# A change to a kernel

A Trainium2 kernel in Tile. Each change is traced through the code before it is run; then its result is given, and at the end why.

## The inputs

From the reference program:

~~~python
D_MODEL = 1024
BATCH = 1
SEQ = 256
DEPTH = 1
CHUNK = 64
Q_BLOCK = 128
HEAD_DIM = 64
D_MIX = D_MODEL
SB_HEADS = 8
SB_WIDTH = SB_HEADS * HEAD_DIM
RW_WIDTH = D_MIX - SB_WIDTH
RW_HEADS = RW_WIDTH // HEAD_DIM
DECAY_LORA = 64
AAA_LORA = 64
GATE_LORA = 128
RW_PROJ = 3 * RW_WIDTH + DECAY_LORA + AAA_LORA + GATE_LORA
PROJ_WIDTH = 3 * SB_WIDTH + RW_PROJ
D_FF = 2816
FFN_HALF = 0.5
RMS_EPS = 1e-6
LNX_EPS = 64e-5
GRID_W = 64
CTX_LEN = 256
EPS = 1e-6
N_HEADS = 8
HEAD_DIM_2 = D_MODEL // 16
QK_W = N_HEADS * 2 * HEAD_DIM_2
V_W = N_HEADS * 2 * HEAD_DIM_2
ATTN_SCALE = HEAD_DIM_2 ** -0.5
ROT_FREQS = HEAD_DIM_2 // 4
ROPE_BASE = 10000.0
LAMBDA_STD = 0.1
F_GROUPS = 4
F_GROUP_DIM = D_MODEL // 8
F_W = F_GROUPS * F_GROUP_DIM
Q_OFF = 0
K_OFF = Q_OFF + QK_W
V_OFF = K_OFF + QK_W
F_OFF = V_OFF + V_W
GA_OFF = F_OFF + F_W
GF_OFF = GA_OFF + D_MODEL
PROJ_W = GF_OFF + D_MODEL
N_GROUPS = 4
EXPERTS_PER_GROUP = 4
N_EXPERTS = N_GROUPS * EXPERTS_PER_GROUP
def setup_inputs(seed=0):
    out = dict(first_inputs(seed))
    for name, value in second_inputs(seed + 1).items():
        if name != "x":
            out[name + "_2"] = value
    return out
def setup_inputs(seed=0):
    import zlib
    import numpy as np
    out = dict(_drawn_inputs(seed))
    spreads = {}
    factors = {'sb_q_norm': 3.624,
     'sb_k_norm': 3.914,
     'rw_w2': 5.597,
     'rw_a0': 3.681,
     'rw_k_k': 4.615,
     'rw_k_a': 3.308,
     'rw_ln_w': 3.91,
     'rw_ln_b': 8.0,
     'norm_ffn2': 3.319,
     'b_mod_2': 3.524,
     'norm1_g_2': 8.0,
     'norm2_g_2': 6.545,
     'lam_q1_2': 64.0,
     'lam_k1_2': 64.0,
     'lam_q2_2': 5.192,
     'lam_k2_2': 4.702,
     'subln_g_2': 8.0,
     'b_router_group_2': 8.0,
     'b_router_expert_2': 8.0,
     'final_g_2': 8.106}
    for name, (base, spread) in spreads.items():
        noise = np.random.default_rng([zlib.crc32(name.encode()), seed]).standard_normal(out[name].shape)
        drawn = base * np.exp(spread * noise) if base else spread * noise
        out[name] = __import__('jax').numpy.asarray(drawn.astype(out[name].dtype))
    for name, factor in factors.items():
        out[name] = (out[name] * factor).astype(out[name].dtype)
    return out
~~~

## The kernel

This version passes the check below. Parts that the changes do not touch are left out, as marked.

~~~python
import itertools
import math
from contextlib import ExitStack
import numpy as np
import concourse.bass as bass
import concourse.tile as tile
from concourse import mybir
F32 = mybir.dt.float32
F32R = mybir.dt.float32r
I32 = mybir.dt.int32
AF = mybir.ActivationFunctionType
OP = mybir.AluOpType
AX = mybir.AxisListType
PSUM = bass.MemoryType.PSUM
T, D, FF = 256, 1024, 2816
EPS = 1e-6
KAP = math.exp(-0.5)
BIG = 1024.0
# ... lines 19 to 27 left out
def constants():
# ... lines 29 to 40 left out
    hs = np.zeros((128, 4, 8), np.float32)
# ... lines 42 to 64 left out
    for cc in (c1, c):
        off, parts, o = {}, [], 0
        for k, v in cc.items():
# ... lines 68 to 70 left out
            parts.append(v)
        out.append((np.ascontiguousarray(np.concatenate(parts, 1)), off))
    return out
(CST1, OFF1), (CST2, OFF2) = constants()
CFG = dict(
    w={"c": 21.4, "z": 6.45, "t": 3.54, "x": 0.93, "u": 0.77, "p": 1.74, "q": 5.56, "e": 7, "a": 3.58,
       "v": 0.58, "o": 2.14, "g": 16.23, "m0": 0.93, "m": 4.02, "ss": 1.8, "prep": 20, "nt": 27.85, "c2": 1.01,
       "od": 1.94, "gp": 8.5, "gb": 1.04, "vx": 0.63, "vu": 0.93, "ot": 2.37, "lo": 0.49, "lm": 1.64,
       "xv": 0.31, "tf": 3.04},
    hp=100, hot={"r": 100, "c": 50, "w": 100, "a": 50},
    nm=17, m1=4,
    order=("sssssssssssssssssssssssssssssssssrrssssPrrrrrrrsrrrrrVrrrrrrrrrrrvvvvvvvvvvvvrvrvrvrvGarvrvvrvarrvrr"
# ... lines 83 to 93 stand in the diff
    nc = tc.nc
    es = ExitStack()
    with es:
        try:
            _body(tc, nc, es, I, out, dbg or {}, stop, dict(CFG, **(R or {})))
        except Stop:
            pass
def _body(tc, nc, es, I, out, dbg, stop, R):
    pool = lambda name, bufs, **k: es.enter_context(tc.tile_pool(name=name, bufs=bufs, **k))
# ... lines 103 to 108 stand in the diff
    P = {"s": "", "tag": {"a": "s", "b": "s", "p": "r", "g": "r"}, "ps": 0, "n": 0, "n2": 0, "busy": False}
    gens, prio = {}, {}
    def phase(name):
        ph.close()
        P["pool"] = ph.enter_context(tc.tile_pool(name=name, bufs=1, reuse_waits="tile"))
        P["psum"] = ph.enter_context(tc.tile_pool(name="ps" + name, bufs=1, space=PSUM, reuse_waits="tile"))
# ... lines 115 to 121 stand in the diff
        return P["pool"].tile([128, w], dt, name=name, tag="k" + t, bufs=P["b"][t])
    def t4(name, dt=F32, tag=None):
        return alloc("4", 1024, name, dt, tag)
    def t2(name, dt=F32, tag=None):
        return alloc("2", 512, name, dt, tag)
    def t1(name, dt=F32, tag=None):
        return alloc("1", 256, name, dt, tag)
    def sm(name, w=16):
        assert w <= 32
        return alloc("m", 32, name, F32, None)[:, :w]
    def pa(name):
        t = pp.tile([128, 512], F32, name=name, tag="A", bufs=4)
        return t
    def pc(name, t):
        t = P["psum"].tile([128, 1024], F32, name=name, tag=t, bufs=1)
        return t
    def grab(keep=0):
        while len(P["free"]) <= keep:
            yield True
        return P["free"].pop()
    def pc2(name, t=None):
        if t is None:
            P["n2"] += 1
            t = "CD"[P["n2"] % 2]
        if P["pairs"]:
            t = pc(name, t)
            return [t[:, 0:512], t[:, 512:1024]]
        return [P["psum"].tile([128, 512], F32, name=name, tag=f"{t}{n}", bufs=1) for n in range(2)]
    def start(key, g, off=None):
        gens[key], prio[key] = g, None if off is None else tc.cur_priority + off
    def step(key, n=None):
        s0, p0 = P["s"], tc.cur_priority
        P["s"] = key
        if prio[key] is not None:
            tc.cur_priority = prio[key]
        run(gens[key], n)
        P["s"] = s0
        if prio[key] is not None:
            prio[key] = tc.cur_priority
            tc.cur_priority = p0
    def f32(ap):
        return ap.bitcast(F32)
    def dump(name, ap):
        if name in dbg:
            nc.gpsimd.dma_start(dbg[name], ap)
    def tables(name):
        tc.keep_in_program_order(ACT.preload_act_table_set(name + "_and_others"))
    def mark(name):
        if stop == name:
            raise Stop()
    mm = PE.matmul
    def mm3(o, l, r, first, last):
# ... lines 174 to 199 stand in the diff
            low = lambda: (sub or DVE).tensor_tensor(lo, r, f32(hi), op=OP.subtract)
            if not later:
                low()
        return hi, lo, low
    def picker(hl_, n):
        per = 1024 // n
        def w(k):
            s_ = slice(n * (k % per), n * (k % per) + n)
            return hl_[k // per][0][:, s_], hl_[k // per][1][:, s_]
        return w
    def chunk(src, nk, n):
        raw = load(src, nk, n)
        return picker([split_w(raw, i) for i in range(nk * n // 1024)], n)
    def cols(w, c0, n, k0=0, nk=8):
        return chunk(w[k0 * 128:(k0 + nk) * 128, c0:c0 + n], nk, n)
    def fm256(w, c0, h, l, nk=8, wk=None, ps=None):
        wk = wk() if wk else cols(w, c0, 256, 0, nk)
        ps = pa("pj") if ps is None else ps
        for f in range(2):
            for k in range(nk):
                wh, wl = wk(k)
                s_ = slice(128 * f, 128 * f + 128)
                mm3(ps[:, 256 * f:256 * f + 256], (wh[:, s_], wl[:, s_]), (h(k), l(k)), k == 0, k == nk - 1)
        return ps
    def fm256_steps(w, c0, h, l):
        while P["busy"]:
            yield True
        P["busy"] = True
        wk = cols(w, c0, 256)
        ps = pa("pj")
        for f in range(2):
            for k in range(8):
                wh, wl = wk(k)
# ... lines 233 to 238 left out
    def proj_tm_steps(w, c0, h, l, ps):
        for kh in range(2):
# ... lines 241 to 243 left out
            wk = cols(w, c0, 512, 4 * kh, 4)
            for k in range(4):
                K = 4 * kh + k
                wh, wl = wk(k)
# ... lines 248 to 286 left out
    def proj_tm(w, c0, h, l, ps, pre=None):
        for kh in range(2):
            wk = pre[kh]() if pre else cols(w, c0, 512, 4 * kh, 4)
# ... lines 290 to 305 left out
    def down256(w, j, lh, ps, first, last, by_block=False):
        wk = chunk(w[256 * j:256 * j + 256, :], 2, 1024)
        if by_block:
            last3(wk, lambda f, b: lh(f, b), ps, first, last)
            return
        for f, b in [(f, b) for f in range(2) for b in range(len(ps))]:
            wh, wl = wk(f)
            hh, ll = lh(f, b)
            for n in range(2):
                s_ = slice(512 * n, 512 * n + 512)
                mm(ps[b][n], hh, wh[:, s_], start=first and f == 0, stop=False)
                mm(ps[b][n], hh, wl[:, s_], start=False, stop=False)
            for n in range(2):
                s_ = slice(512 * n, 512 * n + 512)
                mm(ps[b][n], ll, wh[:, s_], start=False, stop=last and f == 1)
    def yield_value(g):
        while True:
            try:
                next(g)
            except StopIteration as e:
                return e.value
    def run(g, n=None):
        k = 0
        while n is None or k < n:
            try:
                next(g)
            except StopIteration:
                return False
            k += 1
        return True
    c1 = cp.tile([128, CST1.shape[1]], F32, name="c1")
    vec = cp.tile([128, NV], F32, name="vec")
    C = lambda k: c1[:, OFF1[k][0]:OFF1[k][0] + OFF1[k][1]]
    V = lambda k, i=0, n=1: vec[:, VEC[k][0] + i:VEC[k][0] + i + n]
# ... lines 340 to 346 left out
    ones = cp.tile([128, 128], F32, name="ones")
    POOL.memset(ones, 1.0)
    ident = cp.tile([128, 128], F32, name="ident")
    POOL.affine_select(out=ident, in_=ones, pattern=[[1, 128]], compare_op=OP.is_equal, fill=0.0, base=0,
                       channel_multiplier=-1)
    H = [cp.tile([128, 1024], F32R, name=f"H{i}") for i in range(4)]
# ... lines 353 to 357 left out
    tt = DVE.tensor_tensor
    top, bot = slice(0, 64), slice(64, 128)
    halves = (top, bot)
    def rsqrt(o, ss, scale, eps, n):
        ms = sm("ms", n)
        DVE.tensor_scalar(ms, ss, scale, eps, op0=OP.mult, op1=OP.add)
# ... lines 364 to 371 left out
    def normed(xs, name):
        res, rss = [], []
        for b in range(2):
            xn, rs = t4(name), sm("rs", 1)
            mean_square(rs, xs[b], xn)
            res.append(xn)
            rss.append(rs)
        for b in range(2):
            for n in range(2):
                s_ = slice(512 * n, 512 * n + 512)
                DVE.tensor_scalar(res[b][:, s_], xs[b][:, s_], rss[b], None, op0=OP.mult)
        return res
    def hl(name, tag=None):
# ... lines 385 to 393 left out
    def trans_split(xn, sc, bias, name, tag=None):
# ... lines 395 to 410 left out
    def split2(dh, dl, src):
        ACT.activation(dh, src, AF.Copy)
        tt(dl, src, f32(dh), op=OP.subtract)
    def lead(xs, src, nk, n, sc, bias=None, evac=None, fk=0):
        h, l = hl("", "H")
        xn, rs = [t4("xn") for _ in range(2)], [sm("rs", 1) for _ in range(2)]
# ... lines 417 to 429 left out
        with tc.manual_schedule(engines={mybir.EngineType.Activation, mybir.EngineType.DVE, mybir.EngineType.Pool}):
            if evac is None:
                silu_c()
            raw, raw1 = load(src[0], nk, n, 2 if evac is None else 1), load(src[1], nk, n)
# ... lines 434 to 474 left out
    def swiglu(xs, g, wg, wu, wd, pre=None):
# ... lines 476 to 478 left out
        else:
            xn = normed(xs, "xn")
# ... lines 481 to 483 left out
        acc = [pc2("acc") for _ in range(2)]
        nch = FF // 256
        pend = None
        def down(j, hT, order=False):
            s_ = lambda f, b: slice(256 * f + 128 * b, 256 * f + 128 * b + 128)
            down256(wd, j, lambda f, b: (hT[0][:, s_(f, b)], hT[1][:, s_(f, b)]), acc, j == 0, j == nch - 1, order)
        for j in range(nch):
            if j == 2 and c1dma:
                c1dma()
            pg = fm256(wg, 256 * j, h, l, 8, w0)
            pu = fm256(wu, 256 * j, h, l, 8, w1)
            w0 = w1 = None
            hp = t2("hp")
            hT = (t2("hTh", F32R), t2("hTl", F32R))
            ACT.activation(hp, pg, AF.Silu)
            tt(hp, hp, pu, op=OP.mult)
            split2(hT[0], hT[1], hp)
            if pend:
                down(*pend)
            pend = (j, hT)
            yield
        down(*pend, True)
        def add(b, n):
            o = xs[b][:, 512 * n:512 * n + 512]
            DVE.scalar_tensor_tensor(o, acc[b][n], 0.5, o, op0=OP.mult, op1=OP.add)
        M["evac"] = add
        yield
    SC = cp.tile([128, 8, 32], F32, name="SC")
    def silu_c():
        POOL.memset(SC, 0.0)
# ... lines 514 to 519 stand in the diff
        nc.sync.dma_start(t, bass.AP(tensor=I["brow"].tensor, offset=I["brow"].offset + 2048 * (c - 1),
                                     ap=[[512, 4], [0, 32], [1, 512]]))
# ... lines 522 to 527 stand in the diff
        for n in range(2):
            mm(pg, onesr[q], hl_[n][q], start=n == 0, stop=n == 1, tile_position=(32 * j, 0))
        return pg
    w2i = I["w_in_2"]
    col = lambda t: (lambda k: t[:, k:k + 1])
    def modv(name, v, r, norm=None):
        t = cp.tile([128, 8], F32, name=name)
        src = modF[:, v // 2, :, 2 * (v % 2):2 * (v % 2) + 2, r].rearrange("p b j -> p j b")
        tv = t.rearrange("p (j b) -> p j b", j=2)
        if norm is None:
            DVE.tensor_copy(tv, src)
        else:
            DVE.tensor_scalar(tv, src, 1.0, None, op0=OP.add)
            tt(t, t, V(norm, 0, 8), op=OP.mult)
        mods[name] = t
    mod_src = lambda c, k: I["w_mod_2"][128 * k:128 * k + 128, 2048 * c:2048 * c + 2048]
    loaded, todo = {}, [(c, k) for c in range(3) for k in range(8)]
    def mod_load():
        c, k = todo.pop(0)
        loaded[c, k] = [t4("wm") for _ in range(2)]
        for n in range(2):
            nc.sync.dma_start(loaded[c, k][n], mod_src(c, k)[:, 1024 * n:1024 * n + 1024])
    def modulation():
        mrs = [cp.tile([128, 512], F32, name=f"modr{i}") for i in range(2)]
        for c in range(3):
            mr = mrs[c % 2]
            for kh in range(2):
                ps = pa("modp")
                for k in range(4 * kh, 4 * kh + 4):
                    wm = loaded.pop((c, k), None)
                    if wm is None:
                        todo.remove((c, k))
                        raw = st.tile([128, 2048], F32, name="raw", tag="raw", bufs=R["raw"])
# ... lines 561 to 571 left out
            pt = pa("modt")
# ... lines 573 to 620 left out
        ps = [pa("vcp") for _ in range(2)]
# ... lines 622 to 628 left out
    pre = lead(x, [I[n][:, 0:256] for n in ("ffn1_gate", "ffn1_up")], 8, 256, gain("n1"), fk=2)
    for i, _ in enumerate(swiglu(x, gain("n1"), I["ffn1_gate"], I["ffn1_up"], I["ffn1_down"], pre)):
# ... lines 631 to 656 left out
        return psq[c] if c in psq else (yield from fm256_steps(win, c, M["hT"], M["lT"]))
    def proj4(c0, mu0, name, xo=None):
        xo = xo or t4(name)
# ... lines 660 to 664 left out
    def rwkv():
        hT, lT = M["hT"], M["lT"]
# ... lines 667 to 670 left out
        ps = yield from win256(3072)
# ... lines 672 to 680 left out
        for dst, lh, rh, bias in ((sw, w2a[0:64], tw[0:64], "w0"), (av, w2a[64:128], xW[64:128, 0:256], "a0")):
            for jj in range(2):
# ... lines 683 to 691 left out
                yield wait("lo")
# ... lines 693 to 709 left out
        DVE.tensor_tensor_scan(cs, E1, sw, 0.0, op0=OP.mult, op1=OP.add)
        tt(sw, cs, sw, op=OP.subtract)
# ... lines 712 to 717 left out
        tt(kk, kk, sq, op=OP.mult)
# ... lines 719 to 724 left out
        tt(kf, kf, xK, op=OP.mult)
        tt(av, kk, av, op=OP.mult)
# ... lines 727 to 776 left out
        X = t2("X")
# ... lines 778 to 790 left out
        ps = pa("zp")
# ... lines 792 to 795 left out
        ps = pa("tp")
# ... lines 797 to 799 left out
        tt(T2, Tm, ps, op=OP.add)
# ... lines 801 to 808 left out
        pz, pt = pa("zp"), pa("tp")
# ... lines 810 to 832 left out
        XV = []
# ... lines 834 to 914 left out
            DVE.scalar_tensor_tensor(kf[:, s], xR[:, s], V("rk", j), kf[:, s], op0=OP.mult, op1=OP.mult)
# ... lines 916 to 1009 left out
        hT, lT = M["hT"], M["lT"]
# ... lines 1011 to 1024 left out
        sqs = []
# ... lines 1026 to 1107 left out
    def rows_tm(w, h, l, ps, js=range(4)):
# ... lines 1109 to 1127 left out
        acc = M["acc"] = [None, None]
# ... lines 1129 to 1164 left out
        for _ in range(R["nm"]):
# ... lines 1166 to 1169 left out
    with tc.manual_schedule(engines={mybir.EngineType.PE}):
# ... lines 1171 to 1174 left out
    acc = M["acc"]
# ... lines 1176 to 1182 left out
    for i, _ in enumerate(swiglu(x, lambda k: V("n2", k), I["ffn2_gate"], I["ffn2_up"], I["ffn2_down"])):
# ... lines 1184 to 1199 left out
    DVE.tensor_reduce(l2, lpp, axis=AX.X, op=OP.add)
# ... lines 1201 to 1203 left out
    DVE.tensor_scalar(nl, nl, LAM_INIT, None, op0=OP.subtract)
    ps = pa("nlp")
# ... lines 1206 to 1221 left out
        tt(o, o, t, op=OP.add)
# ... lines 1223 to 1255 left out
    gk, gq = qk_proj(1024, KlT, 1.0, w0), qk_proj(0, QT, 0.125)
    gv = v_proj()
# ... lines 1258 to 1294 left out
        def back(h, qb, a, rc):
            if h % 4 == 0:
                if qb == 0:
                    pav["t"] = pc2("pav", "C")
                pav[qb] = pav["t"][qb]
            pt = pa("aT")
            for kb in range(4):
                PE.transpose(pt[:, 128 * kb:128 * kb + 128], a[:, 128 * kb:128 * kb + 128], ident)
            aT = t2("aT")
            ACT.activation(aT, pt, AF.Copy)
            hv = slice(128 * (h % 4), 128 * (h % 4) + 128)
            for kb in range(4):
                mm(pav[qb][:, hv], aT[:, 128 * kb:128 * kb + 128], vsrc(kb, h), start=kb == 0, stop=kb == 3)
            o = heads[qb][:, 128 * h:128 * h + 128]
            DVE.tensor_scalar(o, pav[qb][:, hv], rc[:, 0:1], None, op0=OP.mult)
            ACT.activation(sq8, o, AF.Square, accum_out=ss8[qb][:, h:h + 1])
# ... lines 1311 to 1328 left out
        prev = None
# ... lines 1330 to 1351 left out
    def fourier():
# ... lines 1353 to 1357 left out
        for b in range(2):
            for gg in range(2):
                ps = pa("fft")
                for g in range(2):
                    G = 2 * gg + g
# ... lines 1363 to 1366 left out
        for gg in range(2):
            ps = pa("fft2")
            for g in range(2):
                G = 2 * gg + g
# ... lines 1371 to 1392 left out
    sc2, sh2 = mods["sc2"], mods["sh2"]
# ... lines 1394 to 1400 left out
        tt(shw, wr, b8(sh2), op=OP.mult)
        DVE.tensor_reduce(shs, shw.rearrange("p k n -> p n k"), axis=AX.X, op=OP.add)
        tt(wr, wr, b8(sc2), op=OP.mult)
        ps = pa("rbp")
# ... lines 1405 to 1419 left out
    run(gf_)
    g1b, g2b, sc2b = t4("gb"), K4[3], K4[0]
    part = lambda t, n: t[:, 512 * n:512 * n + 512]
    for n in range(2):
        ACT.activation(part(g1b, n), mod_bcast(mhl[0], n), AF.Copy)
        ACT.activation(part(g2b, n), mod_bcast(mhl[1], 2 + n), AF.Copy)
        DVE.scalar_tensor_tensor(part(sc2b, n), mod_bcast(mhl[1], n), 1.0, part(n2b, n), op0=OP.add, op1=OP.mult)
    aTh, aTl = (lambda k, n=n: aT_[k // 4][n][:, 256 * (k % 4):256 * (k % 4) + 256] for n in range(2))
    yh, yl = hl("y2")
    for i in range(4):
        pA = fm256(I["w_attn_out_2"], 256 * i, aTh, aTl)
        s_ = slice(512 * (i % 2), 512 * (i % 2) + 512)
        ya = t2("ya")
        gated(ya, sga[i // 2][:, s_], pA)
        tt(ya, ya, yF[i // 2][:, s_], op=OP.add)
        for f in range(2):
            k, yf = 2 * i + f, ya[:, 256 * f:256 * f + 256]
            ACT.activation(yh(k), yf, AF.Copy, scale=0.5)
            DVE.scalar_tensor_tensor(yl(k), yf, 0.5, f32(yh(k)), op0=OP.mult, op1=OP.subtract)
    acc = [pc2("acc") for _ in range(2)]
    rows_tm(I["w_out_2"], yh, yl, acc)
    route = tc.manual_schedule(engines={mybir.EngineType.DVE, mybir.EngineType.Activation})
    route.__enter__()
    for b in range(2):
        for n in range(2):
            s_ = slice(512 * n, 512 * n + 512)
            t = t2("mixt")
# ... lines 1447 to 1460 stand in the diff
            ps = pa("trp")
            for k in range(4):
                o = 512 * kh + 128 * k
                PE.transpose(ps[:, 128 * k:128 * k + 128], x[b][:, o:o + 128], ident)
            t = t2("xT")
            if b:
                DVE.tensor_copy(t, ps)
            else:
                ACT.activation(t, ps, AF.Copy)
            xT.append(t)
        xTs.append(xT)
        sq, rs = t4("sq"), sm("rs", 1)
        mean_square(rs, x[b], sq)
        rss.append(rs)
        sqs.append(sq)
    for b in range(2):
# ... lines 1477 to 1608 stand in the diff
        av = a.rearrange("p (b n) -> p b n", b=2)
# ... lines 1610 to 1647 stand in the diff
    pt_(ex, gl, b4(gm), op=OP.subtract)
    ACT.activation(ed, ed, AF.Exp)
    wg = fold(ex, "wg", OP.add)
    den = sm("den", 2)
    POOL.tensor_scalar(den, dd, 1.0, None, op0=OP.add)
    pt_(den, den, wg, op=OP.mult)
    DVE.reciprocal(den, den)
    pt_(dd, dd, den, op=OP.mult)
    gates, g2_ = s3("gates"), s3("g2")
# ... lines 1657 to 1746 stand in the diff
        mean_square(rs[b], moe[b], sq)
        for n in range(2):
            o, m, f = part(xn[b], n), part(moe[b], n), part(fg, n)
            if b and n:
                DVE.scalar_tensor_tensor(o, m, rs[b], f, op0=OP.mult, op1=OP.mult)
            else:
                tt(o, m, f, op=OP.mult)
                if n:
                    DVE.tensor_scalar(o, o, rs[b], None, op0=OP.mult)
                else:
                    ACT.activation(o, o, AF.Copy, scale=rs[b])
            (nc.sync if n else nc.scalar).dma_start(out[0, 128 * b:128 * b + 128, 512 * n:512 * n + 512], o)
def arrays_of(inputs):
    a = {k: np.ascontiguousarray(np.asarray(v)) for k, v in inputs.items()}
    f = lambda v: v.reshape(-1, 128).T
    src = dict(n1=a["norm_ffn1"], nm=a["norm_mix"], n2=a["norm_ffn2"], g1n=a["norm1_g_2"], g2n=a["norm2_g_2"],
               sbq=np.concatenate([a["sb_q_norm"][0]] * 2), sbk=np.concatenate([a["sb_k_norm"][0]] * 2),
               sbo=a["sb_out_norm"], mu=a["rw_mu"], w0=a["rw_w0"], a0=a["rw_a0"], kk=a["rw_k_k"],
               ka=a["rw_k_a"], rk=a["rw_r_k"], c=a["c_2"], cc=a["c_ctx_2"], subln=a["subln_g_2"])
    src["bm"] = a["b_mod_2"].reshape(3, 4, 4, 128).transpose(0, 2, 1, 3)
    d = {"vecs": np.ascontiguousarray(np.concatenate([f(src[k].reshape(-1)) for k in VEC], 1)),
# ... lines 1768 to 1772 left out
    for k in ("ffn1_gate", "ffn1_up", "ffn1_down", "w_in", "rw_w2", "rw_a2", "rw_g2", "w_out", "ffn2_gate",
              "ffn2_up", "ffn2_down", "w_mod_2", "w_in_2", "w_attn_out_2", "w_four_out_2", "w_out_2",
              "w_router_group_2", "w_router_expert_2", "w_exp_gate_2", "w_exp_up_2", "w_exp_down_2"):
# ... lines 1776 to 1796 left out
~~~

## The check

Each version is built for the chip and then run in the instruction-level simulator with its race detector on. The run must end, and the outputs must be finite and agree with the reference within bounds. A version can fail by a data race, a semaphore race, a deadlock, NaN or inf, wrong values, a read of memory that it has not written, or a refusal by the build. The simulator fills memory that was never written with NaN and refuses most reads of bytes that still belong to an earlier tile. Tile gives a tile its slot at its first write; tiles of one tag take their slots in the order in which the code first writes them, while other ready work may be reordered; a deadlock over slots is found when the kernel is built. The race detector takes semaphore waits and drains, with what follows from them, as order. Queue order serves between TensorE's matmuls and transposes, except in the row-tile case below; on another engine it does not order a compute instruction's write after an earlier compute instruction's read, whatever the distance. It also counts as data races, when nothing orders them, two engines on one PSUM bank and 32-partition quadrant, reads included; two matmuls from different row tiles of one tiling mode into one bank and quadrant; and two Pool instructions in which different Q7 cores both read or both write the same 16 partitions, the cores being counted from each operand's start partition. A wait on an engine's compute instruction covers its earlier compute instructions. Most reads of SBUF or PSUM bytes last written under another tensor's name are refused, padding included.

## Change 1, to the kernel above

~~~diff
--- before.py
+++ after.py
@@ -83,11 +83,11 @@
            "rrrrrabbrrrrrrrbmCWrrrrmmaammabbbamaababbabrrmmambbrrarrmmarrbrampmbbpppaambmpppppaabbcwwwwbmwwwwbmw"
            "wwwmmmmccwwwwrrmmcccwwCwWmmcrrccccrrmccrrrrrcmmcmmccrgggrmmrrrmcrrccccrrgrrccrrcmrrrrcmcgwrrcGcrrrcr"
            "ccrcrcgrmccrcccgccccwwccccccccccccwwwwwwwwwwwwwwwwwww"),
-    raw=4, hi=3, fp=1, f0=(1, 0), mi=13, ri=5, hn=(9, 11), gk=(1, 4), pk=(0, 1, 2), re=(1, 1),
+    raw=4, hi=3, fp=1, f0=(1, 0), mi=13, ri=5, hn=(9, 11),
     ffn={"4": 16, "2": 11, "1": 2, "m": 12},
     mid={"r4": 9, "r2": 6, "r1": 7, "rm": 16, "v4": 3, "s4": 6, "sm": 6, "gm": 4, "m2": 2, "mm": 2, "pm": 4, "cm": 4, "c1": 2},
     blk={"4": 15, "2": 14, "1": 8, "m": 25},
-    moe={"4": 8, "o4": 1, "2": 5, "1": 2, "m": 30, "raw": 5, "hl": 1})
+    moe={"4": 4, "xe": 2, "oh": 2, "2": 5, "1": 3, "m": 30, "raw": 9}, ovp=3)
 class Stop(Exception):
     pass
 def body(tc, I, out, dbg=None, stop=None, R=None):
@@ -103,6 +103,9 @@
     cp = pool("cst", 1)
     st = pool("stage", 1)
     pp = pool("psum", 1, space=PSUM)
+    hs = ExitStack()
+    es.enter_context(hs)
+    split = hs.enter_context(tc.tile_pool(name="split", bufs=1, reuse_waits="tile"))
     ph = ExitStack()
     es.enter_context(ph)
     PE, ACT, DVE, POOL = nc.tensor, nc.scalar, nc.vector, nc.gpsimd
@@ -115,7 +118,7 @@
         P["pairs"] = name == "mid"
         P["b"] = R[name]
         return P["pool"]
-    def alloc(kind, w, name, dt, tag):
+    def alloc(kind, w, name, dt, tag=None):
         t = (P["tag"].get(P["s"], P["s"]) if tag is None else tag) + kind
         if t not in P["b"]:
             t = kind
@@ -174,26 +177,28 @@
         mm(o, l[0], r[0], start=first, stop=False)
         mm(o, l[0], r[1], start=False, stop=False)
         mm(o, l[1], r[0], start=False, stop=last)
-    nraw, nsplit = [0], [0]
-    def load(src, nk, n, parts=1):
+    nraw = [0]
+    def raw_tile():
         raw2 = P["b"].get("raw", 0)
         if raw2 and nraw[0] % (R["raw"] + raw2) >= R["raw"]:
             raw = P["pool"].tile([128, 2048], F32, name="rawb", tag="rawb", bufs=raw2)
         else:
             raw = st.tile([128, 2048], F32, name="raw", tag="raw", bufs=R["raw"])
         nraw[0] += 1
+        return raw
+    def load_rows(src, k):
+        raw = raw_tile()
+        nc.sync.dma_start(raw, src.rearrange("(p k) n -> p (k n)", k=k))
+        return raw
+    def load(src, nk, n, parts=1):
+        raw = raw_tile()
         rv, sv = raw[:, :nk * n].rearrange("p (k n) -> p k n", k=nk), src.rearrange("(k p) n -> p k n", p=128)
         m = nk // parts
         for i in range(parts):
             nc.sync.dma_start(rv[:, m * i:m * i + m], sv[:, m * i:m * i + m])
         return raw
     def split_w(raw, i, sub=None, later=False):
-        more = P["b"].get("hl", 0)
-        if more and nsplit[0] % (R["hi"] + more) >= R["hi"]:
-            hi, lo = (P["pool"].tile([128, 1024], F32R, name=n, tag=n + "b", bufs=more) for n in ("hi", "lo"))
-        else:
-            hi, lo = (st.tile([128, 1024], F32R, name=n, tag=n, bufs=R["hi"]) for n in ("hi", "lo"))
-        nsplit[0] += 1
+        hi, lo = (split.tile([128, 1024], F32R, name=n, tag=n, bufs=R["hi"]) for n in ("hi", "lo"))
         r = raw[:, 1024 * i:1024 * i + 1024]
         with tc.high_priority(R["hp"] if P["ps"] else 1):
             ACT.activation(hi, r, AF.Copy)
@@ -514,6 +519,7 @@
         for r, nm in ((0, "c"), (1, "cc")):
             ACT.activation(SC[:, :, r], V(nm, 0, 8), AF.Silu)
     modF = cp.tile([128, 3, 4, 4, 2], F32, name="modF")
+    sh2p = cp.tile([128, 8], F32, name="sh2p")
     mrow, mods, M = {}, {}, {}
     def mod_split(c):
         t = t2("brow")
@@ -522,6 +528,11 @@
         tt(t, t, mrow[c], op=OP.add)
         h_, l_ = t2("mh", F32R), t2("ml", F32R)
         split2(h_, l_, t)
+        if c == 1:
+            pt = pa("shp")
+            for j in range(4):
+                PE.transpose(pt[:, 128 * j:128 * j + 128], t[:, j:512:4], ident)
+            DVE.tensor_copy(sh2p.rearrange("p (h j) -> p j h", h=2), pt.rearrange("p (j n) -> p j n", j=4)[:, :, 64:128:32])
         return h_, l_
     def mod_bcast(hl_, j):
         pg, q = pa("gbp"), slice(32 * j, 32 * j + 1)
@@ -1447,14 +1458,16 @@
             tt(t, acc[b][n], g1b[:, s_], op=OP.mult)
             tt(x[b][:, s_], x[b][:, s_], t, op=OP.add)
         dump(f"x4_{b}", x[b])
+    ph.close()
+    hs.close()
     mp = phase("moe")
     L = mp.tile([128, 2, 20], F32, name="L", tag="L", bufs=1)
     pl, pt, lg = pa("lgp"), pa("lgt"), t2("lg")
-    xTs, rss, sqs, xnh, xnl = [], [], [], [], []
+    xTs, rss, sqs = [], [], []
+    xnh, xnl = H[0:2], H[2:4]
     ltr = t1("ltr", F32R)
     DVE.tensor_copy(ltr[:, 0:128], C("lt"))
     DVE.tensor_copy(ltr[:, 128:256], ones)
-    selr = mp.tile([128, 8], F32R, name="selr", tag="selr", bufs=1).rearrange("p (b n) -> p b n", b=2)
     for b in range(2):
         xT = []
         for kh in range(2):
@@ -1477,132 +1490,63 @@
         s_ = slice(128 * b, 128 * b + 128)
         for k in range(8):
             mm(pl[0:20, s_], wr[:, k, :], xTs[b][k // 4][:, 128 * (k % 4):128 * (k % 4) + 128], start=k == 0, stop=k == 7)
+    rows4 = lambda t: t.rearrange("p (h q j) -> p h j q", h=2, j=4)
+    tiles4 = lambda t: t.rearrange("p (h j q) -> p h j q", h=2, j=4)
     for b in range(2):
-        DVE.scalar_tensor_tensor(sqs[b], x[b], rss[b], sc2b, op0=OP.mult, op1=OP.mult)
-        h_, l_ = t4("xnh", F32R), t4("xnl", F32R)
-        xnh.append(h_)
-        xnl.append(l_)
-    xn_lo = lambda b: tt(xnl[b], sqs[b], f32(xnh[b]), op=OP.subtract)
+        for h in range(2):
+            DVE.scalar_tensor_tensor(tiles4(sqs[b])[:, h], rows4(x[b])[:, h], rss[b], rows4(sc2b)[:, h], op0=OP.mult,
+                                     op1=OP.mult)
     ACT.activation(xnh[0], sqs[0], AF.Copy)
     ACT.activation(lg[0:20, 0:256], pl[0:20, 0:256], AF.Copy)
     ACT.activation(xnh[1], sqs[1], AF.Copy)
     for b in range(2):
+        POOL.tensor_tensor(xnl[b], sqs[b], f32(xnh[b]), op=OP.subtract)
+    for b in range(2):
         PE.transpose(pt[:, 32 * b:32 * b + 20], lg[0:20, 128 * b:128 * b + 128], ident[0:20, 0:20])
     for b in range(2):
         DVE.scalar_tensor_tensor(L[:, b], pt[:, 32 * b:32 * b + 20], rss[b], rbias, op0=OP.mult, op1=OP.add)
-    def expert(e, gate, xh, xl, yacc, first, last, pre=None):
-        pg, pu = pa("pg"), pa("pu")
-        for w, ps in ((I["w_exp_gate_2"], pg), (I["w_exp_up_2"], pu)):
-            for kh in range(2):
-                wk = pre or cols(w[e], 0, 512, 4 * kh, 4)
-                pre = None
-                for k in range(4):
-                    K = 4 * kh + k
-                    wh, wl = wk(k)
-                    mm(ps, xh(K), wh, start=K == 0, stop=False)
-                    mm(ps, xh(K), wl, start=False, stop=False)
-                    mm(ps, xl(K), wh, start=False, stop=K == 7)
-            if ps is pg:
-                hp = t2("hp")
-                ACT.activation(hp, pg, AF.Silu)
-            yield
-        DVE.scalar_tensor_tensor(hp, pu, gate, hp, op0=OP.mult, op1=OP.mult)
-        yield
-        pt = pa("eT")
-        for f in range(4):
-            PE.transpose(pt[:, 128 * f:128 * f + 128], hp[:, 128 * f:128 * f + 128], ident)
-        hh, hl_ = t2("hTh", F32R), t2("hTl", F32R)
-        split2(hh, hl_, pt)
-        yield
-        for j in range(2):
-            s_ = lambda f: slice(128 * (2 * j + f), 128 * (2 * j + f) + 128)
-            down256(I["w_exp_down_2"][e], j, lambda f, b: (hh[:, s_(f)], hl_[:, s_(f)]), [yacc],
-                    first and j == 0, last and j == 1, last)
-        yield
-    def pipeline(gens, begun=False, between=None):
-        prev = out = None
-        for g, after in gens:
-            if not begun:
-                run(g, 1)
-            if out:
-                out()
-                out = None
-            if prev:
-                run(prev[0], 1)
-            run(g, 1 if begun else 2)
-            begun = False
-            if prev:
-                run(prev[0])
-                if prev[1]:
-                    out = prev[1]()
-            prev = (g, after)
-        run(prev[0])
-        if out:
-            out()
-        if between:
-            between()
-        prev[1]()()
-    def scatter(yacc, back, first):
-        yf, yh_, yl_ = t4("yf"), t4("yh", F32R), t4("yl", F32R)
-        for n in range(2):
-            s_ = slice(512 * n, 512 * n + 512)
-            tt(yf[:, s_], yacc[n], g2b[:, s_], op=OP.mult)
-            ACT.activation(yh_[:, s_], yf[:, s_], AF.Copy)
-            tt(yl_[:, s_], yf[:, s_], f32(yh_[:, s_]), op=OP.subtract)
-        def add():
-            for b in range(2):
-                for n in range(2):
-                    s_ = slice(512 * n, 512 * n + 512)
-                    ps = pa("scat")
-                    mm(ps, back[:, 128 * b:128 * b + 128], yh_[:, s_], start=True, stop=False)
-                    mm(ps, back[:, 128 * b:128 * b + 128], yl_[:, s_], start=False, stop=True)
-                    tt(moe[b][:, s_], (x if first else moe)[b][:, s_], ps, op=OP.add)
-        return add
-    def group_experts(pre):
-        for g in range(4):
-            yacc = pc2("yacc")
-            s_ = slice(128 * g, 128 * g + 128)
-            for e in range(4):
-                xh, xl = (lambda k, s_=s_: xk(xgh, k)[:, s_]), (lambda k, s_=s_: xk(xgl, k)[:, s_])
-                after = (lambda g=g, yacc=yacc: scatter(yacc, ohT[:, 256 * g:256 * g + 256], g == 0)) if e == 3 else None
-                yield expert(4 * g + e, gsl[:, 4 * g + e:4 * g + e + 1], xh, xl, yacc, e == 0, e == 3, pre), after
-                pre = None
     def s3(name, n=4):
         return sm(name, 2 * n).rearrange("p (b n) -> p b n", b=2)
     b4 = lambda t, n=4: t[:, :, None].to_broadcast([128, 2, n])
+    g4 = lambda t: t[:, :, :, None].to_broadcast([128, 2, 4, 4])
+    e4 = lambda t: t[:, :, None, :].to_broadcast([128, 2, 4, 4])
+    big = lambda name, dt=F32: mp.tile([128, 2, 16], dt, name=name, tag=name, bufs=1)
+    by4 = lambda t: t.rearrange("p b (g e) -> p b g e", g=4)
     w4 = C("w4")[:, None, :].to_broadcast([128, 2, 4])
-    def max_steps(v, name, one=None):
+    def largest(v, name):
         m, e, r = sm(name + "m", 2), s3(name), sm(name + "r", 2)
         DVE.tensor_reduce(m, v, axis=AX.X, op=OP.max)
-        yield
         tt(e, v, b4(m), op=OP.is_equal)
-        yield
         tt(e, e, w4, op=OP.mult)
-        yield
         DVE.tensor_reduce(r, e, axis=AX.X, op=OP.max)
-        yield
-        one = e if one is None else one
-        tt(one, e, b4(r), op=OP.is_equal)
-        yield
-        return m, one
-    gl, le = L[:, :, 0:4], L[:, :, 4:20].rearrange("p b (g e) -> p b g e", g=4)
-    gm = yield_value(max_steps(gl, "sel", selr))[0]
-    sel = f32(selr)
+        tt(e, e, b4(r), op=OP.is_equal)
+        return m, e
+    gl, le = L[:, :, 0:4], by4(L[:, :, 4:20])
+    gm, sel = largest(gl, "sel")
+    lsel = big("lsel")
+    tt(by4(lsel), le, g4(sel), op=OP.mult)
+    ls = by4(lsel)
+    tt(ls[:, :, 0:2], ls[:, :, 0:2], ls[:, :, 2:4], op=OP.add)
+    leg, msk, e12 = s3("leg"), s3("msk"), s3("e12")
+    tt(leg, ls[:, :, 0], ls[:, :, 1], op=OP.add)
+    m1, e1_ = largest(leg, "e1")
+    DVE.scalar_tensor_tensor(msk, e1_, -3e38, leg, op0=OP.mult, op1=OP.add)
+    m2, e2_ = largest(msk, "e2")
+    tt(e12, e1_, e2_, op=OP.add)
+    m16 = big("m16", F32R)
+    tt(by4(m16), g4(sel), e4(e12), op=OP.mult)
     pr = pa("rank")
-    mm(pr[:, 0:4], ltr[:, 0:128], selr[:, 0, :], start=True, stop=True)
-    mm(pr[:, 4:8], ltr[:, 0:128], selr[:, 1, :], start=True, stop=False)
-    mm(pr[:, 4:8], ltr[:, 128:256], selr[:, 0, :], start=False, stop=True)
-    xn_lo(0)
-    iota4 = C("iota")[:, None, :].to_broadcast([128, 4, 128])
-    oh = []
-    for b in range(2):
-        t = t2("oh", F32R)
-        tt(t.rearrange("p (g s) -> p g s", g=4), iota4, pr[:, 4 * b:4 * b + 4, None].to_broadcast([128, 4, 128]),
-           op=OP.is_equal)
-        oh.append(t)
-    xn_lo(1)
-    pr8 = s3("pr8")
-    DVE.tensor_copy(pr8, pr[:, 0:8].rearrange("p (b n) -> p b n", b=2))
+    mm(pr[:, 0:16], ltr[:, 0:128], m16[:, 0, :], start=True, stop=True)
+    mm(pr[:, 16:32], ltr[:, 0:128], m16[:, 1, :], start=True, stop=False)
+    mm(pr[:, 16:32], ltr[:, 128:256], m16[:, 0, :], start=False, stop=True)
+    oh = [alloc("oh", 1024, "oh", F32R, "") for _ in range(2)]
+    for e0, n in ((0, 4), (4, 12)):
+        for b in range(2):
+            tt(oh[b].rearrange("p (e s) -> p e s", e=16)[:, e0:e0 + n],
+               C("iota")[:, None, 0:64].to_broadcast([128, n, 64]),
+               pr[:, 16 * b + e0:16 * b + e0 + n, None].to_broadcast([128, n, 64]), op=OP.is_equal)
+    pr16 = big("pr16")
+    DVE.tensor_copy(pr16, pr[:, 0:32].rearrange("p (b n) -> p b n", b=2))
     pt_ = POOL.tensor_tensor
     def fold(v, name, op, n=2):
         a, r = sm(name + "a", 4), sm(name + "f", 2)
@@ -1610,38 +1554,6 @@
         pt_(av, v[:, :, 0:2], v[:, :, 2:4], op=op)
         pt_(r[:, :, None], av[:, :, 0:1], av[:, :, 1:2], op=op)
         return r
-    lsel = mp.tile([128, 2, 4, 4], F32, name="lsel", tag="lsel", bufs=1)
-    pt_(lsel, le, sel[:, :, :, None].to_broadcast([128, 2, 4, 4]), op=OP.mult)
-    pt_(lsel[:, :, 0:2], lsel[:, :, 0:2], lsel[:, :, 2:4], op=OP.add)
-    leg = s3("leg")
-    pt_(leg, lsel[:, :, 0], lsel[:, :, 1], op=OP.add)
-    pk = {}
-    def picks():
-        for v, name in ((leg, "e1"), (None, "e2")):
-            if v is None:
-                v = s3("msk")
-                DVE.scalar_tensor_tensor(v, pk["e1"][1], -3e38, leg, op0=OP.mult, op1=OP.add)
-                yield
-            pk[name] = yield from max_steps(v, name)
-    picking = picks()
-    raw = load(I["w_exp_gate_2"][0][0:512], 4, 512)
-    pre = []
-    xgh = [t4("xgh", F32R) for _ in range(4)]
-    xgl = H
-    xk = lambda t, k: t[k // 2][:, 512 * (k % 2):512 * (k % 2) + 512]
-    for k in range(8):
-        ps = pa("gat")
-        s_ = slice(128 * k, 128 * k + 128)
-        for b in range(2):
-            mm(ps, xnh[b][:, s_], oh[b], start=b == 0, stop=False)
-            mm(ps, xnl[b][:, s_], oh[b], start=False, stop=b == 1)
-        ACT.activation(xk(xgh, k), ps, AF.Identity, bias=sh2[:, k:k + 1])
-        DVE.scalar_tensor_tensor(xk(xgl, k), ps, sh2[:, k:k + 1], f32(xk(xgh, k)), op0=OP.add, op1=OP.subtract)
-        run(picking, 2 if k in R["pk"] else 1)
-        if k in R["gk"]:
-            pre.append(split_w(raw, len(pre)))
-    run(picking)
-    (m1, e1_), (m2, e2_) = pk["e1"], pk["e2"]
     ed = sm("ed", 10)
     ex, dd = ed[:, 0:8].rearrange("p (b n) -> p b n", b=2), ed[:, 8:10]
     pt_(dd, m2, m1, op=OP.subtract)
@@ -1657,90 +1569,170 @@
     pt_(gates, e1_, b4(den), op=OP.mult)
     pt_(g2_, e2_, b4(dd), op=OP.mult)
     pt_(gates, gates, g2_, op=OP.add)
-    ghl = mp.tile([128, 2, 8], F32R, name="ghl", tag="ghl", bufs=1)
-    POOL.tensor_copy(ghl[:, :, 0:4], gates)
-    pt_(ghl[:, :, 4:8], gates, f32(ghl[:, :, 0:4]), op=OP.subtract)
-    rk = s3("rk")
-    pt_(rk, pr8, sel, op=OP.mult)
-    slot = fold(rk, "slot", OP.add)
-    pre = picker(pre, 512)
-    gsl = sm("gsl", 16)
-    experts = group_experts(pre)
-    e0 = next(experts)
-    run(e0[0], R["re"][0])
-    route.__exit__(None, None, None)
-    run(e0[0], R["re"][1])
-    pgs = pa("gsl")
-    for g in range(4):
-        for b in range(2):
-            mm(pgs[:, 8 * g:8 * g + 8], oh[b][:, 128 * g:128 * g + 128], ghl[:, b, :], start=b == 0, stop=b == 1)
-    pgv, gv = pgs[:, 0:32].rearrange("p (g n) -> p g n", n=8), gsl.rearrange("p (g n) -> p g n", n=4)
-    DVE.tensor_copy(gv, pgv[:, :, 0:4])
-    tt(gv, gv, pgv[:, :, 4:8], op=OP.add)
-    ohT = t4("ohT", F32R, "o")
-    for gg in range(2):
-        pt = pa("oht")
-        for g in range(2):
-            for b in range(2):
-                G = 2 * gg + g
-                PE.transpose(pt[:, 256 * g + 128 * b:256 * g + 128 * b + 128], f32(oh[b][:, 128 * G:128 * G + 128]), ident)
-        DVE.tensor_copy(ohT[:, 512 * gg:512 * gg + 512], pt)
-    ov = sm("ov", 2)
-    POOL.tensor_scalar(ov, slot, 128.0 - BIG, None, op0=OP.is_ge)
-    po = pa("ovp")
-    for b in range(2):
-        mm(po[0:1, 0:1], ov[:, b:b + 1], ones[:, 0:1], start=b == 0, stop=b == 1)
-    novi = mp.tile([1, 1], I32, name="novi", tag="novi", bufs=1)
-    DVE.tensor_copy(novi, po[0:1, 0:1])
-    g16 = mp.tile([128, 2, 4, 4], F32, name="g16", tag="g16", bufs=1)
-    pt_(g16, sel[:, :, :, None].to_broadcast([128, 2, 4, 4]), gates[:, :, None, :].to_broadcast([128, 2, 4, 4]), op=OP.mult)
-    slot2 = mp.tile([128, 2], F32, name="slot2", tag="slot2", bufs=1)
-    POOL.tensor_scalar(slot2, slot, -128.0, None, op0=OP.add)
+    ghl = mp.tile([128, 2, 2, 4], F32R, name="ghl", tag="ghl", bufs=1)
+    POOL.tensor_copy(ghl[:, :, 0], gates)
+    pt_(ghl[:, :, 1], gates, f32(ghl[:, :, 0]), op=OP.subtract)
+    gov, ov, ovs = big("gov"), big("ov"), sm("ovs", 2)
+    POOL.tensor_scalar(ov, pr16, 64.0 - BIG, None, op0=OP.is_ge)
+    pt_(by4(ov), by4(ov), g4(sel), op=OP.mult)
+    pt_(by4(ov), by4(ov), e4(e12), op=OP.mult)
+    pt_(by4(gov), by4(ov), e4(gates), op=OP.mult)
     moe, fg = K4[0:2], K4[2]
     nc.gpsimd.dma_start(fg, bass.AP(tensor=I["final_g_2"].tensor, offset=I["final_g_2"].offset, ap=[[0, 128], [1, D]]))
+    gsl = sm("gsl", 8)
+    novi = mp.tile([1, 1], I32, name="novi", tag="novi", bufs=1)
+    xe, hps, yaccs, hTs, backs = {}, {}, {}, {}, {}
+    experts = (I["w_exp_gate_2"], I["w_exp_up_2"], I["w_exp_down_2"])
+    def gather(p):
+        t = xe[p] = alloc("xe", 1024, "xe", F32, "")
+        for h in range(2):
+            ps = pa("gat")
+            for j in range(4):
+                o, s_ = ps[:, 128 * j:128 * j + 128], slice(512 * h + 128 * j, 512 * h + 128 * j + 128)
+                for b in range(2):
+                    r = oh[b][:, 128 * p:128 * p + 128]
+                    mm(o, xnh[b][:, s_], r, start=b == 0, stop=False)
+                    mm(o, xnl[b][:, s_], r, start=False, stop=b == 1)
+            v = lambda a: a.rearrange("p (j n) -> p j n", j=4)
+            tt(v(t[:, 512 * h:512 * h + 512]), v(ps), sh2p[:, 4 * h:4 * h + 4, None].to_broadcast([128, 4, 128]), op=OP.add)
+    def places():
+        ps = pa("gsl")
+        for p in range(8):
+            o = ps[:, 4 * p:4 * p + 4].rearrange("p (h i) -> p h i", h=2)
+            for b in range(2):
+                mm(o, oh[b][:, 128 * p:128 * p + 128], ghl[:, b, :, 2 * (p % 2):2 * (p % 2) + 2], start=b == 0, stop=b == 1)
+        v = ps[:, 0:32].rearrange("p (q h i) -> p q h i", h=2, i=2)
+        for u, s_ in enumerate(halves):
+            DVE.tensor_copy(gsl[s_], v[s_, :, 0, u])
+            tt(gsl[s_], gsl[s_], v[s_, :, 1, u], op=OP.add)
+        DVE.tensor_reduce(ovs, ov, axis=AX.X, op=OP.add)
+        po = pa("ovp")
+        for b in range(2):
+            mm(po[0:1, 0:1], ovs[:, b:b + 1], ones[:, 0:1], start=b == 0, stop=b == 1)
+        DVE.tensor_copy(novi, po[0:1, 0:1])
+    def back(p):
+        t = backs[p] = t1("back", F32R)
+        ps = pa("oht")
+        for b in range(2):
+            PE.transpose(ps[:, 128 * b:128 * b + 128], f32(oh[b][:, 128 * p:128 * p + 128]), ident)
+        DVE.tensor_copy(t, ps[:, 0:256])
+    def pair_mm(o, l, r, first, last):
+        for u in range(2):
+            mm(o[halves[u]], l[:, 64 * u:64 * u + 64], r[u], start=first, stop=last, tile_position=(0, 64 * u))
+    def product(p, w, ps):
+        for h in range(2):
+            raw = [load_rows(w[2 * p + u][512 * h:512 * h + 512], 4) for u in range(2)]
+            for j in range(4):
+                k = 4 * h + j
+                pair_mm(ps, xe[p][:, 128 * k:128 * k + 128], [r[:, 512 * j:512 * j + 512] for r in raw], k == 0, k == 7)
+    def gate(p):
+        ps = pa("pg")
+        product(p, experts[0], ps)
+        hps[p] = t2("hp")
+        ACT.activation(hps[p], ps, AF.Silu)
+    def up(p):
+        ps = pa("pu")
+        product(p, experts[1], ps)
+        DVE.scalar_tensor_tensor(hps[p], ps, gsl[:, p:p + 1], hps[p], op0=OP.mult, op1=OP.mult)
+    def hidden_T(hp):
+        ps = pa("eT")
+        for f in range(4):
+            o = 256 * (f // 2) + f % 2
+            PE.transpose(ps[:, 128 * f:128 * f + 128], hp[:, o:256 * (f // 2) + 256:2], ident)
+        t = t2("hT")
+        ACT.activation(t, ps, AF.Copy)
+        return t
+    def down(p):
+        yaccs[p] = pc2("yacc")
+        for j in range(2):
+            raw = [load_rows(experts[2][2 * p + u][256 * j:256 * j + 256], 2) for u in range(2)]
+            for i in range(2):
+                f = 2 * j + i
+                for n in range(2):
+                    o = 1024 * i + 512 * n
+                    pair_mm(yaccs[p][n], hTs[p][:, 128 * f:128 * f + 128], [r[:, o:o + 512] for r in raw], f == 0, f == 3)
+    def scatter(p):
+        yf, yh_, yl_ = t4("yf"), t4("yh", F32R), t4("yl", F32R)
+        for n in range(2):
+            s_ = slice(512 * n, 512 * n + 512)
+            tt(yf[:, s_], yaccs[p][n], g2b[:, s_], op=OP.mult)
+            ACT.activation(yh_[:, s_], yf[:, s_], AF.Copy)
+            tt(yl_[:, s_], yf[:, s_], f32(yh_[:, s_]), op=OP.subtract)
+        def add():
+            for b in range(2):
+                for n in range(2):
+                    s_, r = slice(512 * n, 512 * n + 512), backs[p][:, 128 * b:128 * b + 128]
+                    ps = pa("scat")
+                    mm(ps, r, yh_[:, s_], start=True, stop=False)
+                    mm(ps, r, yl_[:, s_], start=False, stop=True)
+                    tt(moe[b][:, s_], (moe if p else x)[b][:, s_], ps, op=OP.add)
+        return add
     def overflow():
-        nov = nc.values_load(novi, min_val=0, max_val=128)
+        nov = nc.values_load(novi, min_val=0, max_val=512)
         with tc.If(nov > 0):
-            oo = []
+            xo = []
             for b in range(2):
-                t = t2("oh", F32R)
-                DVE.tensor_scalar(t[:, 0:128], C("iota"), slot2[:, b:b + 1], None, op0=OP.is_equal)
-                oo.append(t)
-            back = t2("ohT", F32R)
-            pt = pa("oht")
+                t, xT = t4("yf"), t4("xo")
+                tt(t, f32(xnh[b]), f32(xnl[b]), op=OP.add)
+                for k in range(8):
+                    ps = pa("gat")
+                    PE.transpose(ps[:, 0:128], t[:, 128 * k:128 * k + 128], ident)
+                    DVE.tensor_scalar(xT[:, 128 * k:128 * k + 128], ps[:, 0:128], sh2p[:, k:k + 1], None, op0=OP.add)
+                xo.append(xT)
+            acc = [pc2("yacc") for _ in range(2)]
+            for e in range(16):
+                hp = [t2("hp") for _ in range(2)]
+                for w in range(2):
+                    ps = [pa("pg") for _ in range(2)]
+                    for h in range(2):
+                        raw = load_rows(experts[w][e][512 * h:512 * h + 512], 4)
+                        for j in range(4):
+                            k = 4 * h + j
+                            for b in range(2):
+                                mm(ps[b], xo[b][:, 128 * k:128 * k + 128], raw[:, 512 * j:512 * j + 512], start=k == 0,
+                                   stop=k == 7)
+                    for b in range(2):
+                        if w:
+                            DVE.scalar_tensor_tensor(hp[b], ps[b], gov[:, b, e:e + 1], hp[b], op0=OP.mult, op1=OP.mult)
+                        else:
+                            ACT.activation(hp[b], ps[b], AF.Silu)
+                hT = [hidden_T(t) for t in hp]
+                for j in range(2):
+                    raw = load_rows(experts[2][e][256 * j:256 * j + 256], 2)
+                    for i in range(2):
+                        f = 2 * j + i
+                        for b in range(2):
+                            for n in range(2):
+                                o = 1024 * i + 512 * n
+                                mm(acc[b][n], hT[b][:, 128 * f:128 * f + 128], raw[:, o:o + 512], start=e == 0 and f == 0,
+                                   stop=e == 15 and f == 3)
             for b in range(2):
-                PE.transpose(pt[:, 128 * b:128 * b + 128], f32(oo[b][:, 0:128]), ident)
-            DVE.tensor_copy(back[:, 0:256], pt[:, 0:256])
-            pgs = pa("gsl")
-            for b in range(2):
-                mm(pgs[:, 0:16], f32(oo[b][:, 0:128]), g16[:, b].rearrange("p g e -> p (g e)"), start=b == 0, stop=b == 1)
-            go = sm("gsl", 16)
-            DVE.tensor_copy(go, pgs[:, 0:16])
-            xo = normed(x, "xn")
-            xoh, xol = [], []
-            for b in range(2):
-                h_, l_ = t4("xnh", F32R), t4("xnl", F32R)
-                ACT.activation(h_, xo[b], AF.Copy)
-                tt(l_, xo[b], f32(h_), op=OP.subtract)
-                xoh.append(h_)
-                xol.append(l_)
-            xeh, xel = t4("xgh", F32R), t4("xgl", F32R)
-            for k in range(8):
-                ps = pa("gat")
-                s_ = slice(128 * k, 128 * k + 128)
-                for b in range(2):
-                    mm(ps[:, 0:128], xoh[b][:, s_], oo[b][:, 0:128], start=b == 0, stop=False)
-                    mm(ps[:, 0:128], xol[b][:, s_], oo[b][:, 0:128], start=False, stop=b == 1)
-                t = t2("gt_")[:, 0:128]
-                DVE.tensor_scalar(t, ps[:, 0:128], sc2[:, k:k + 1], sh2[:, k:k + 1], op0=OP.mult, op1=OP.add)
-                ACT.activation(xeh[:, s_], t, AF.Copy)
-                tt(xel[:, s_], t, f32(xeh[:, s_]), op=OP.subtract)
-            yacc = pc2("yacc")
-            add = lambda: scatter(yacc, back, False)
-            pipeline([(expert(e, go[:, e:e + 1], lambda k: xeh[:, 128 * k:128 * k + 128],
-                              lambda k: xel[:, 128 * k:128 * k + 128], yacc, e == 0, e == 15), add if e == 15 else None)
-                      for e in range(16)])
-    pipeline(itertools.chain([e0], experts), True, overflow)
+                for n in range(2):
+                    s_, t = slice(512 * n, 512 * n + 512), t2("hp")
+                    tt(t, acc[b][n], g2b[:, s_], op=OP.mult)
+                    tt(moe[b][:, s_], moe[b][:, s_], t, op=OP.add)
+    gather(0)
+    route.__exit__(None, None, None)
+    with tc.manual_schedule(engines={mybir.EngineType.PE}):
+        add = None
+        for p in range(8):
+            gate(p)
+            if p:
+                down(p - 1)
+                add = scatter(p - 1)
+            else:
+                places()
+            up(p)
+            if p < 7:
+                gather(p + 1)
+            back(p)
+            if add:
+                add()
+            if p == R["ovp"]:
+                overflow()
+            hTs[p] = hidden_T(hps[p])
+        down(7)
+        scatter(7)()
     part = lambda t, n: t[:, 512 * n:512 * n + 512]
     xn, sq, rs = [t4("xn") for _ in range(2)], t4("sq"), [sm("rs", 1) for _ in range(2)]
     for b in range(2):
~~~

### Trace

1. Hunks in order.
- CFG: drops `gk`, `pk`, `re`; moe becomes `"4": 4, "xe": 2, "oh": 2, "2": 5, "1": 3, "m": 30, "raw": 9`; adds `ovp=3`.
- New pool `split`, in ExitStack `hs`, holds the `hi`/`lo` tags.
- `alloc` gets a default tag. `raw_tile` and `load_rows` are new. `split_w` loses its moe branch.
- `sh2p` [128,8] in `cp`; `mod_split(1)` adds four transposes and a copy.
- Before moe: `ph.close()`, `hs.close()`. `xnh`, `xnl` become `H[0:2]`, `H[2:4]`; `selr` goes.
- Normalised rows are stored permuted. Routing builds a 16-column mask and ranks with 64 slots per expert.
- Experts run in pairs on column tiles, in plain F32; a new dense overflow path runs at p = 3.

2. Pools and space. `split` opens before `ph` and closes after it, so the order stays LIFO; `phase` closes an already empty `ph` and enters again. Is `split_w` called after `hs.close()`? The new moe code calls only `load_rows`, so no. Moe pool, old: 32+4+10+2+3.75+40+8 = 99.75 KiB, with stage 32+24. New: 16+8+8+10+3+3.75+72 = 120.75 KiB, with stage 32 alone. The sum falls from 155.75 to 152.75 KiB, plus a few 128-byte tiles. Other phases grow by `sh2p` only, 32 bytes before padding.

3. `sh2p`. `brow` gives partition 32j+r row j of chunk c. `mod_bcast(mhl[0], n)` reads g1 at j=0,1 of c=1, so shift 2 is j=2,3, at partitions 64 and 96. The transpose gives pt[q,128j+p] = t[p,4q+j]. The slice `64:128:32` takes both partitions, so sh2p[q,4h+j] = sh2[512h+4q+j]. All of t was already read by `split2`, so no unwritten byte is newly read. One more `pa` tile is taken and freed by the copy; the call site is left out.

4. Permutation. `rows4` reads x[512h+4q+j] and `tiles4` puts it at 512h+128j+q. `load_rows(...,4)` puts weight row 512h+4p+j in columns 512j. For k=4h+j, `xe[p][:,128k:]` holds feature 512h+4q+j on partition q: they agree at k=0, 5 and 7. For down, `hidden_T` takes hp[:, 256j+i::2], so partition q holds hidden 256j+2q+i; `load_rows(...,2)` puts row 256j+2q+i at 1024i. For f=3 the slice is 257:512:2, 128 elements. Agreement again.

5. H reuse. Could H still be read by earlier work? `xnh` writes follow `rows_tm` in program order, and Tile adds the read-to-write waits on the same tile names. `xnl` is written by Pool from SBUF operands only. Each is fully written before `gather(0)`. `sc2b` is `K4[0]`, also `moe[0]`; its last read is the normalisation, before the first `add`.

6. Routing. `lsel` = le·sel; groups 0:2 add 2:4, then 0 adds 1, so `leg` is the chosen group's logits. m16 = sel × e12 marks two of sixteen. The old test `slot >= 128 - BIG` and the equality with iota imply a rank offset of −BIG for a selected token, and an iota with the same offset. With 64 columns, ranks 0..63 match; a selected rank of 64 gives `64.0 - BIG`, which sets `ov`. Unselected entries also set it, but the multiplies by sel and e12 clear them. b=1 adds the ones product of b=0. The three rank products finish one group before the next `start` in that bank.

7. Gates. `ghl[:, b, :, 2*(p%2):...]` picks hi/lo and two experts. Pair p holds experts 2p and 2p+1, which are group p//2 and members 2(p%2)+u. p=0 gives members 0,1; p=3 gives 2,3 of group 1; p=7 gives 2,3 of group 3. Output is four columns per pair, 32 in all. `gsl[s_]` takes u=0 on partitions 0..63 and u=1 on 64..127, matching the slot order of `oh`. The add has one PSUM operand.

8. `pair_mm`. Do the two starts erase each other? The Trainium skill's PSUM page limits clearing to one bank and the written quadrants: u=0 covers 0,1 and u=1 covers 2,3. Both use all rows and position (0,64u), matching the output start partition. These are different column tiles, which that page allows in one bank on disjoint partitions; the row-tile collision does not apply. Both operands are F32.

9. Slots in the pair loop. `xe`: xe[p+1] is written only after `up(p)`; two suffice. `1`: backs[p-1] and backs[p] until `add`, with ltr finished; three suffice. `4`: yf, yh, yl, four available. `2`: early, lg plus four xT make five; later hps[p] and hTs[p-1]. Raw: 13 tiles, each product needs two at once. PSUM: C0, C1, D0, D1 and four A banks, eight in all. `m`: the routing names come to fewer than 30. No cycle appears on the PE program order: `add` of p−1 uses the scatter made two calls earlier, after `down(p-1)`.

10. Overflow at p=3. Live outside: hps[3], xe[3], xe[4], backs[3]. Inside, t2 needs hp×2 and hT×2, with hps[3] exactly five. At e=1 new hp tiles take those freed by `hidden_T` of e=0; new hT follow the finished down products. t4 needs yf, xo, yf, xo: four, after scatter(2) is consumed. The two `pc2` take all four C/D banks, with yaccs[2] already read and yaccs[3] not begun. The accumulators keep `start` to e=0, f=0, each in its own bank. `moe` has been written by add(0..2). The counter is at most 512, as `max_val` says.

11. Overflow values. t is xnh+xnl in permuted layout; transposing column block k and adding `sh2p[:, k]` gives the same features as `gather`. `gov` holds gates only for ranks of 64 or more, which `oh` omitted, so no token is counted twice. It remains in doubt whether `tc.If` is taken inside `manual_schedule` of PE without complaint; nothing printed contradicts it.

12. Scatter. `back` transposes [tokens, slots] to [slots, tokens]; `add` multiplies by yh and yl. p=0 reads x, later ones moe, and the tail calls down(7), scatter(7)() with backs[7] and hTs[7] in place. Empty slots have gate 0 over finite hidden values, because gather gives sh2 there.

13. Weighing. No printed line leads to a fault. The riskiest new access is the paired write of one PSUM bank by two column tiles, closed by `o[halves[u]]` with `tile_position=(0, 64 * u)`. Next is the t2 pressure in overflow, exactly five of five. The remaining doubt lies in the unseen call site of `mod_split` and the conditional in a scheduled region. The forecast is that the version passes.

Verdict before the run: it passes the check (chance of passing: 76 in 100).

### Result

The version deadlocked.

~~~text
DeadlockException: Deadlock detected!
Tile hp_9681 (needed by I-9622, BassTileConditionalBlock from kernel.py::1672) is waiting for a slot of tag 'k2' of pool 'moe' (bufs=5); only 1 of that tag's slots is held (by hp_9487), but this control-flow block can't start until as many are free as its body uses.
If the tiles on a line above must be live at the same time, raise bufs= for their tag or give some of them another tag.
  line 1785, in kernel: with _tile.TileContext(nc) as tc:
~~~

## Trying a fix

Step 10 counted `hps[3]` plus the body's two `hp` and two `hT` as "exactly five", but a conditional block does not start while its body's slots are short. The message puts tag `k2` of pool `moe` at bufs=5, with one slot held by `hp_9487` and `hp_9681` refused one for the block. In code order the outside `k2` tile still in use at `overflow()` is `hps[3]`: `gate(3)` and `up(3)` wrote it, while `hTs[p] = hidden_T(hps[p])` stands after the call. That read cannot pass the block, and the block cannot get the slot. Four free slots did not suffice, so the body is charged all five. The line of the change that sets it off is `hps[p] = t2("hp")`, with `overflow()` called at `ovp=3`. One repair is to leave no outside `k2` tile live there. Raising bufs may only let the body use more, and moving the call would give up `ovp=3`; a tag of its own for `hps` is narrower.

~~~diff
--- before.py
+++ after.py
@@ -88,5 +88,5 @@
     mid={"r4": 9, "r2": 6, "r1": 7, "rm": 16, "v4": 3, "s4": 6, "sm": 6, "gm": 4, "m2": 2, "mm": 2, "pm": 4, "cm": 4, "c1": 2},
     blk={"4": 15, "2": 14, "1": 8, "m": 25},
-    moe={"4": 4, "xe": 2, "oh": 2, "2": 5, "1": 3, "m": 30, "raw": 9}, ovp=3)
+    moe={"4": 4, "xe": 2, "oh": 2, "hp": 1, "2": 5, "1": 3, "m": 30, "raw": 9}, ovp=3)
 class Stop(Exception):
     pass
@@ -1629,5 +1629,5 @@
         ps = pa("pg")
         product(p, experts[0], ps)
-        hps[p] = t2("hp")
+        hps[p] = alloc("hp", 512, "hp", F32, "")
         ACT.activation(hps[p], ps, AF.Silu)
     def up(p):
~~~

`hps[3]` moves to tag `khp`, so all five `k2` slots can be free at the block; `hTs[2]` was last read by `down(2)`. One `khp` slot serves, since `hidden_T(p)` reads it before the products of `gate(p + 1)` in PE order. Space grows by 2 KiB, to 154.75 KiB plus small tiles, against 155.75 before. The body's four `k4` slots are free after `add()`. What remains is a second fault hidden behind the build stop, in values or races. Chance of passing: 74 in 100.

The patched version passed the check.

The run confirms that giving `hps` its own tag, `khp`, frees `k2` for the block and clears the deadlock, and no second fault showed; the patched version was not run on a chip. The tag still has five slots, and the block could not start with four of them free, so the two runs together put the charge at five. They do not show how Tile arrives at it. The patch cures the fault: `ovp=3` and the dense path stay, and the price is 2 KiB. No other printed place needs the same mending.

## Why change 1 failed

The deciding rule comes from the message: a conditional block starts only when as many slots of a tag are free as its body uses. The body writes 68 tiles of that tag (16 experts × 4, plus 4 at the end), which fits a charge of all five slots; that this number, and not the peak of live tiles, sets the charge is inferred. Before the change `between()` ran after `run(prev[0])` had finished the last expert, so its `hp` was already consumed.

On a chip. The build stops while the instructions are being ordered, so no program exists and nothing reaches a chip.

The trace in hindsight. Step 10 went wrong. It found the exact place, "t2 needs hp×2 and hT×2, with hps[3] exactly five", and closed it because the peak of live tiles fits. That assumed that the body's tiles take slots one by one, as "At e=1 new hp tiles take those freed" says, whereas the block's slots must be free before it starts.

Step 9 concluded "No cycle appears" from the order of PE work, without treating the block as something that waits for slots. Step 11 doubted the conditional inside `manual_schedule`, but the patched version keeps that placement and passes. Step 13 ranked the tight tag only second and still forecast a pass. Its "No printed line leads to a fault" is false: `hps[p] = t2("hp")` and the body's own `t2` calls are printed.

Two smaller statements are also wrong, without bearing on the failure. Step 9 says that `add` uses the scatter made two calls earlier, but `up(p)`, `gather(p + 1)` and `back(p)` stand between `scatter(p - 1)` and `add()`. Step 10 counts `xe[3]` as live across the block, but its last reader is `up(3)`, before `overflow()`. The space sums of step 2 recount correctly.

To carry over. When a `tc.If` is placed, in a loop or outside one, list each tile written before it and last read after it, and check whether the body draws on the same tag. If it does, the slots left must cover all that the body uses, which the peak of simultaneously live tiles can understate.
